# A change to a kernel

A Trainium2 kernel in raw Bass. Each change is traced through the code before it is run; then its result is given, and at the end why.

## The inputs

From the reference program:

~~~python
D_MODEL = 1024
BATCH = 1
SEQ = 512
DEPTH = 2
N_MIXERS = 2
QK_DIM = 64
V_DIM = 2 * QK_DIM
N_HEADS = D_MODEL // V_DIM
ROPE_DIM = QK_DIM // 4
ROPE_THETA = 500000.0
Q_BLOCK = 128
POOL_WINDOWS = (2, 4, 8, 16)
N_POOL_GROUPS = len(POOL_WINDOWS)
POOL_GROUP = D_MODEL // N_POOL_GROUPS
D_FF = 4 * D_MODEL
EPS = 1e-6
LAMBDA_STD = 0.1
kernel_name = "hybrid_diffattn_multiscale_pool_encoder"
_drawn_inputs = setup_inputs
def setup_inputs(seed: int = 0) -> dict:
    key = jax.random.key(seed)
    ks = jax.random.split(key, 20)
    n_attn = (DEPTH + N_MIXERS - 1) // N_MIXERS
    n_pool = DEPTH // N_MIXERS
    f32 = jnp.float32
    nrm = lambda k, shape, s: jax.random.normal(k, shape, f32) * s
    x = jax.random.normal(ks[0], (BATCH, SEQ, D_MODEL), f32)
    offsets = jax.random.randint(ks[1], (BATCH, 1), 0, 4096, dtype=jnp.int32)
    positions = (offsets + jnp.arange(SEQ, dtype=jnp.int32)[None, :]).astype(jnp.int32)
    return {
        "x": x,
        "positions": positions,
        "norm_mix": 1.0 + nrm(ks[2], (DEPTH, D_MODEL), 0.05),
        "norm_mlp": 1.0 + nrm(ks[3], (DEPTH, D_MODEL), 0.05),
        "attn_w_qkv": nrm(ks[4], (n_attn, D_MODEL, 3 * D_MODEL), D_MODEL ** -0.5),
        "attn_w_o": nrm(ks[5], (n_attn, N_HEADS * V_DIM, D_MODEL), (N_HEADS * V_DIM) ** -0.5),
        "attn_q_gain": 1.0 + nrm(ks[6], (n_attn, QK_DIM), 0.05),
        "attn_k_gain": 1.0 + nrm(ks[7], (n_attn, QK_DIM), 0.05),
        "attn_lam_q1": nrm(ks[8], (n_attn, QK_DIM), LAMBDA_STD),
        "attn_lam_k1": nrm(ks[9], (n_attn, QK_DIM), LAMBDA_STD),
        "attn_lam_q2": nrm(ks[10], (n_attn, QK_DIM), LAMBDA_STD),
        "attn_lam_k2": nrm(ks[11], (n_attn, QK_DIM), LAMBDA_STD),
        "attn_sub_gain": 1.0 + nrm(ks[12], (n_attn, V_DIM), 0.05),
        "pool_w": nrm(ks[13], (n_pool, N_POOL_GROUPS, POOL_GROUP, POOL_GROUP), POOL_GROUP ** -0.5),
        "pool_scale": 0.5 + nrm(ks[14], (n_pool, D_MODEL), 0.05),
        "mlp_w1": nrm(ks[15], (DEPTH, D_MODEL, D_FF), D_MODEL ** -0.5),
        "mlp_w2": nrm(ks[16], (DEPTH, D_FF, D_MODEL), D_FF ** -0.5),
    }
def setup_inputs(seed=0):
    import zlib
    import numpy as np
    out = dict(_drawn_inputs(seed))
    spreads = {}
    factors = {'attn_lam_k1': 8.0, 'attn_lam_q2': 8.0}
    for name, (base, spread) in spreads.items():
        noise = np.random.default_rng([zlib.crc32(name.encode()), seed]).standard_normal(out[name].shape)
        drawn = base * np.exp(spread * noise) if base else spread * noise
        out[name] = __import__('jax').numpy.asarray(drawn.astype(out[name].dtype))
    for name, factor in factors.items():
        out[name] = (out[name] * factor).astype(out[name].dtype)
    return out
~~~

## The kernel

This version passes the check below. Parts that the changes do not touch are left out, as marked.

~~~python
import math
from contextlib import ExitStack
import numpy as np
import concourse.bass as bass
from concourse import mybir
F32 = mybir.dt.float32
F32R = mybir.dt.float32r
I32 = mybir.dt.int32
ALU = mybir.AluOpType
ACT = mybir.ActivationFunctionType
AX = mybir.AxisListType
P = 128
D = 1024
S = 512
DFF = 4096
QK = 64
VD = 128
NH = D // VD
ROPE = QK // 4
HALF = ROPE // 2
THETA = 500000.0
WINDOWS = (2, 4, 8, 16)
NG = len(WINDOWS)
GW = D // NG
EPS = 1e-6
NC = D // P
NT = S // P
BANK = 512
SLAB = 8 * BANK
PIECE = SLAB // 4
FB = 512
NB = DFF // FB
CH = FB // P
LAMBDA_INIT = 0.8 - 0.6 * math.exp(-0.3 * 0)
PAD = max(WINDOWS) // 2
BW = P + 2 * PAD
STEPS = NH * NT
PROJ = ((0, 0), (1, 0), (2, 0), (0, 1), (1, 1), (2, 1))
AHEAD = 3
F_V, F_WO, F_X = 8, 12, 20
def filler_steps():
    at = {(u // 2, u % 2): u * 11 // 16 for u in range(2 * F_V)}
    at |= {(F_V + u // 2, u % 2): 11 + u * 7 // 8 for u in range(2 * (F_WO - F_V))}
    at |= {(F_WO, 0): 18, (F_WO + 1, 0): 19, (F_WO, 1): 22, (F_WO + 1, 1): 22}
    at |= {(F_WO + 2 + u // 2, u % 2): 23 + u * 11 // 12 for u in range(2 * (NC - 2))}
    at |= {(F_X + k, u): STEPS + 2 + k // 3 for k in range(NC) for u in range(2)}
    return at
FILL = filler_steps()
TAKE = {f: FILL[f, 1] + 1 for f in range(F_X)}
TAKE |= {f: max(TAKE[f], TAKE[F_V - 1] + 2) for f in range(F_V, F_WO)}
SPLIT = {4: (0, 1, 2, 3), 5: (6, 7, 8, 9), 6: (11, 12, 13, 14), 7: (19, 21, 23, 25)}
LAST = STEPS + 6
def turns():
    seq = [(-1, "q", 0), (-1, "k", 0)]
    for i in range(2, LAST):
        h, phase = divmod(i, NT)
        if i - 2 < STEPS:
            seq.append((i, "map", i - 2))
        if phase == 1 and h + 1 < NH:
            seq.append((i, "q", h + 1))
        if phase == 2 and h + 1 < NH:
            seq.append((i, "k", h + 1))
        if phase == 0 and 0 <= h - 2 < NH:
            seq.append((i, "o", h - 2))
    seq.insert(2, (1, "q", 1))
    return seq
TURNS = turns()
TURN_NO = {(what, n): k for k, (_, what, n) in enumerate(TURNS)}
EXTRA = {step: (what, n) for step, what, n in TURNS if what != "map" and step >= 0}
WO0 = 6
MLP0 = WO0 + 2
POOLS = MLP0 + 2 * NB
MLP1 = POOLS + 1
NSLAB = MLP1 + 2 * NB
MLP_SLAB = (MLP0, MLP1)
Y_MLP = (16, 16 + 8 * NB)
def build_trunk(nc, x, positions, norm_mix, norm_mlp, w_qkv, w_o, q_gain, k_gain, lam_q1, lam_k1,
                lam_q2, lam_k2, sub_gain, pool_w, pool_scale, w1, w2, out):
    ctx = ExitStack()
    with ctx:
        cursor = [-(-nc.sbuf_base // 32) * 32]
        def at(name, shape, dt, offset):
            return nc.alloc_sbuf_tensor_at("s_" + name, shape, dt, offset=offset)
        def size(shape):
            n = 4
            for k in shape[1:]:
                n *= k
            return -(-n // 32) * 32
        def sb(name, shape, dt=F32):
            t = at(name, shape, dt, cursor[0])
            cursor[0] += size(shape)
            return t
        def region(kbytes):
            base = cursor[0]
            cursor[0] += kbytes * 1024
            return base
        def inside(base, *wanted):
            made = []
            for name, shape, dt in wanted:
                made.append(at(name, shape, dt, base))
                base += size(shape)
            return made
        def sem(name):
            return ctx.enter_context(nc.semaphore(name))
# ... lines 105 to 115 left out
        x_again, y_part = inside(h_region, ("x_again", [P, NT, D], F32), ("y_part", [P, NC, S], F32))
# ... lines 117 to 176 left out
        bank = [ctx.enter_context(nc.psum_tensor(f"bank{k}", [P, BANK], F32)) for k in range(8)]
# ... lines 178 to 186 left out
        w_lo_done = sem("w_lo_done")
        consts = sem("consts")
        cols_filled = sem("cols_filled")
        cols_ready = sem("cols_ready")
        sq_done = sem("sq_done")
        v_done = sem("v_done")
        r_done = sem("r_done")
        hn_done = sem("hn_done")
        x_turned = sem("x_turned")
        x_added = sem("x_added")
        x_again_loaded = [sem(f"x_again_loaded{k}") for k in range(NT)]
        hn_turned = sem("hn_turned")
        h_hi_done = sem("h_hi_done")
        h_lo_done = sem("h_lo_done")
        proj_done = sem("proj_done")
        qk_copied = sem("qk_copied")
        qk_squared = sem("qk_squared")
        qk_v_done = sem("qk_v_done")
        qk_r_done = sem("qk_r_done")
# ... lines 206 to 219 left out
        turn_kept = sem("turn_kept")
# ... lines 221 to 227 left out
        y_ready = sem("y_ready")
        y_added = sem("y_added")
# ... lines 230 to 242 left out
        zz_done = sem("zz_done")
# ... lines 244 to 254 left out
        def wait_used(eng, s):
# ... lines 256 to 259 left out
            elif s < MLP0:
                eng.wait_ge(y_ready, NC * (s - WO0 + 1))
            elif s == POOLS:
                eng.wait_ge(zn_ready, NG)
            else:
                layer = int(s > POOLS)
                j, down = divmod(s - MLP_SLAB[layer], 2)
                if down:
                    eng.wait_ge(y_ready, Y_MLP[layer] + NC * (j + 1))
                else:
                    eng.wait_ge(h1_ready, CH * (NB * layer + j + 1))
        def f32(ap):
            return ap.bitcast(F32)
        def turn_dst(what, n):
            if what == "map":
                return aT_hi[:, n % 2, :], aT_lo[:, n % 2, :]
            if what == "o":
                return oT[n][:, 0, :], oT[n][:, 1, :]
            return qkT_hi[n % 2][:, "qk".index(what), :], qkT_lo[n % 2][:, "qk".index(what), :]
        def piece(slab, k):
            if slab < WO0:
                n0 = PROJ[slab][0] * D + PROJ[slab][1] * BANK
                return w_qkv.rearrange("(c p) n -> p c n", p=P)[:, 2 * k:2 * k + 2, n0:n0 + BANK]
            if slab < MLP0:
                return w_o.rearrange("(c p) n -> p c n", p=P)[:, 4 * (slab - WO0) + k, :]
            assert slab == POOLS
            return pool_w[k].rearrange("(c p) n -> p c n", p=P)
        def w1_piece(layer, j, k):
            return w1[layer].rearrange("(c p) n -> p c n", p=P)[:, 2 * k:2 * k + 2, bass.ds(j * FB, FB)]
        def w2_piece(layer, j, k):
            return w2[layer].rearrange("(b k p) n -> p k b n", p=P, k=CH)[:, k, bass.ds(j, 1), :]
# ... lines 291 to 297 left out
            def load(slab, k, src, width=PIECE):
                sp.wait_ge(w_lo_done, slab * 4 + (k - 3))
                dst = raw[k][:, 0:width]
                if len(src.shape) == 3:
                    dst = dst.rearrange("p (a b) -> p a b", a=src.shape[1])
                sp.dma_start(dst, src).then_inc(raw_loaded[k], 16)
# ... lines 304 to 330 left out
        def _(pool):
            g = nc.gpsimd
            links = [0]
            def link(ins):
                links[0] += 1
                ins.then_inc(pool_chain, 1)
                pool.wait_ge(pool_chain, links[0])
# ... lines 338 to 346 left out
            T = [ropet[:, n, :] for n in range(16)]
            ang, whole, rem, low, turns_, part, cnt = T[4], T[5], T[6], T[7], T[8], T[9], T[10]
            MAGIC = 1.5 * 2.0 ** 23
            TWO_PI = 2.0 * math.pi
            LIMIT = 3.1415925
            def round_to(dst, src, scale=1.0):
                link(g.tensor_scalar(dst, src, scale, MAGIC, ALU.mult, ALU.add))
                link(g.tensor_scalar(dst, dst, -MAGIC, None, ALU.add))
            def split12(c):
                m, e = math.frexp(c)
                a = math.ldexp(round(m * 2 ** 12), e - 12)
                return a, float(np.float32(c - a))
            def axpy(dst, c, a, b, scaled=T[12]):
                link(g.tensor_scalar(scaled, a, c, None, ALU.mult))
                link(g.tensor_tensor(dst, scaled, b, ALU.add))
            def angle_digits():
                pool.wait_ge(pos_loaded, 16)
                link(g.tensor_copy(posf[:], posi[:]))
                link(g.tensor_tensor(ang.rearrange("p (t i) -> p t i", i=HALF),
                                     posf[:].unsqueeze(2).to_broadcast([P, NT, HALF]),
                                     inv_freq[:].unsqueeze(1).to_broadcast([P, NT, HALF]), ALU.mult))
                round_to(whole, ang, 2.0 ** -20)
                axpy(rem, -2.0 ** 20, whole, ang)
                round_to(part, rem, 2.0 ** -8)
                axpy(low, -2.0 ** 8, part, rem)
            def fraction(dst, count, unit):
                frac = unit / TWO_PI
                c_a, c_b = split12(frac - round(frac))
                link(g.tensor_scalar(dst, count, c_a, None, ALU.mult))
                round_to(cnt, dst)
                link(g.tensor_tensor(dst, dst, cnt, ALU.subtract))
                axpy(dst, c_b, count, dst)
            def angle_turns():
                link(g.tensor_tensor(turns_, turns_, T[11], ALU.add))
                round_to(cnt, turns_)
                link(g.tensor_tensor(turns_, turns_, cnt, ALU.subtract))
            def less_turns(x_, count, scaled):
                round_to(count, x_, 1.0 / TWO_PI)
                for part_pi in split12(TWO_PI):
                    axpy(x_, -part_pi, count, x_, scaled)
            def angle_reduced():
                less_turns(low, cnt, T[12])
                axpy(low, TWO_PI, turns_, low)
                for n, shift in enumerate((0.0, math.pi / 2)):
                    link(g.tensor_scalar(T[n], low, shift, None, ALU.add))
                less_turns(ropet[:, 0:2, :], ropet[:, 12:14, :], ropet[:, 14:16, :])
                g.tensor_scalar(ropet[:, 0:2, :], ropet[:, 0:2, :], LIMIT, -LIMIT, ALU.min, ALU.max)\
                    .then_inc(rope_reduced, 1)
            def rope_tables():
                pool.wait_ge(rope_act, 1)
                pool.wait_ge(rope_loaded, 16 * 2)
                for n in range(2):
                    for table, src in ((rope_s[n], T[2]), (rope_c[n], T[3])):
                        sv = src.rearrange("p (t i) -> p t i", i=HALF)
                        for hf in range(2):
                            gb = rope_g[:, n:n + 1, hf * HALF:(hf + 1) * HALF].to_broadcast([P, NT, HALF])
                            link(g.tensor_tensor(table[:, :, hf * HALF:(hf + 1) * HALF], sv, gb, ALU.mult))
                g.memset(st_r[:, 7:8], 0.0).then_inc(rope_ready, 1)
# ... lines 405 to 417 left out
            def qk_square(n):
                pool.wait_ge(qk_copied, n + 1)
                if n >= 2:
                    pool.wait_ge(qk_v_done, n - 1)
                g.tensor_tensor(qsq[n % 2][:], qs[n % 4][:], qs[n % 4][:], ALU.mult).then_inc(qk_squared, 1)
            def qk_root(n):
                pool.wait_ge(qk_v_done, n + 1)
                if n >= 2:
                    pool.wait_ge(qk_ready, n - 1)
                g.tensor_tensor(qk_r[:, n % 2, :], qk_v[:, n % 2, :], minus_half[:], ALU.pow)\
                    .then_inc(qk_r_done, 1)
            def turn_lo(what, n):
                k = TURN_NO[what, n]
                hi, lo = turn_dst(what, n)
                pool.wait_ge(turn_kept, k + 1)
                g.tensor_tensor(lo, turn_raw[:, k % 2, :], f32(hi), ALU.subtract).then_inc(turn_lo_done, 1)
            qk_square(0)
# ... lines 435 to 465 left out
            def norm(m):
                for c in range(NC):
# ... lines 468 to 473 left out
                    if c >= 2:
                        pool.wait_ge(n_summed, (NC - 1) * m + c - 1)
                    g.tensor_tensor(nsum[:], first, nsq[:, c % 2, :], ALU.add).then_inc(n_summed, 1)
                pool.wait_ge(n_v, m + 1)
                g.tensor_tensor(st_r[:, 0:NT], st_v[:, 0:NT], minus_half[:, 0:NT], ALU.pow).then_inc(n_r, 1)
# ... lines 479 to 501 left out
        def _(act):
            a = nc.scalar
            act.dma_start(g_bc[:], norm_mix[0].partition_broadcast(P)).then_inc(small_loaded, 16)
            with nc.allow_non_contiguous_dma("positions, 2 KB"):
                act.dma_start(posi[:], positions.rearrange("a (t p) -> p (a t)", p=P)).then_inc(pos_loaded, 16)
            def split_hi(s, k, slot, width=PIECE, free=None):
                act.wait_ge(raw_loaded[k], s * 16 + 16)
                if free is not None:
                    free()
                else:
                    wait_used(act, s - 2)
                a.activation(w_hi[slot][:, k * width:(k + 1) * width], raw[k][:, 0:width], ACT.Copy)\
                    .then_inc(w_hi_done, 1)
            def input_squares(t):
                act.wait_ge(x_loaded[t], 16)
                if t >= 2:
                    act.wait_ge(hn_turned, 2 * (t - 1))
                a.activation(hn[:, t % 2, :], x_nat[:, t, :], ACT.Square, accum_out=st_ss[:, t:t + 1])\
                    .then_inc(sq_done, 1)
            def h_hi(n):
                t, half = n // 2, n % 2
                act.wait_ge(hn_turned, n + 1)
                a.activation(hT_hi[:, 4 * half:4 * half + 4, t * P:(t + 1) * P],
                             bank[4 + n % 4][:].rearrange("p (c t) -> p c t", c=4), ACT.Copy)\
                    .then_inc(h_hi_done, 1)
# ... lines 527 to 538 left out
            def qk_copy(n, src, tile):
                act.wait_ge(proj_done, tile + 1)
                if n >= 4:
                    act.wait_ge(qk_ready, n - 3)
                a.activation(qs[n % 4][:], src[:], ACT.Copy).then_inc(qk_copied, 1)
            def v_hi_part(half, t, src, tile):
                act.wait_ge(proj_done, tile + 1)
                if half:
                    act.wait_ge(qk_ready, 4 * NT)
                a.activation(val_hi[half][:, t, :], src[:], ACT.Copy).then_inc(v_hi_done, 1)
            def keep_turn(what, n):
                k = TURN_NO[what, n]
                hi, _ = turn_dst(what, n)
                act.wait_ge(turned, k + 1)
                scale = 1.0
                if what == "map":
                    if n >= 2:
                        act.wait_ge(pv_done, n - 1)
                elif what == "o":
                    scale = sub_col[:, 0:1]
                else:
                    if n >= 2:
                        act.wait_ge(scored, NT * (n - 1))
                    scale = qk_col[:, 0:1] if what == "q" else qk_col[:, 1:2]
                a.activation(hi, bank[4][:], ACT.Copy, scale=scale).then_inc(turn_hi_done, 1)
                if k >= 2:
                    act.wait_ge(turn_lo_done, k - 1)
                a.activation(turn_raw[:, k % 2, :], bank[4][:], ACT.Copy, scale=scale).then_inc(turn_kept, 1)
            for t in range(NT):
                split_hi(1, t, 1)
# ... lines 569 to 595 left out
            def exps(i):
                act.wait_ge(max_done, i + 1)
                if i >= 2:
                    act.wait_ge(turned, TURN_NO["map", i - 2] + 1)
                for m in range(2):
                    a.activation(probs[i % 2][:, m, :], bank[2 * (i % 2) + m][:], ACT.Exp,
                                 bias=nmax[:, i % 2, m:m + 1],
                                 accum_out=lsum[:, i % 2, m:m + 1]).then_inc(exp_done, 1)
            for i in range(LAST + 1):
                if i - 1 in EXTRA:
                    keep_turn(*EXTRA[i - 1])
                if i >= 7 and (i - 7) % NT == 0:
                    h = (i - 7) // NT
                    act.wait_ge(pv_done, NT * h + NT)
                    if h >= 2:
                        act.wait_ge(turned, TURN_NO["o", h - 2] + 1)
                    a.activation(oc[:, h % 2, :], bank[5][:], ACT.Copy).then_inc(o_copied, 1)
                if 2 <= i < STEPS + 2:
                    keep_turn("map", i - 2)
                if i < STEPS:
                    exps(i)
                for f in range(F_X):
                    if TAKE[f] == i and f < F_V:
                        qk_copy(2 * NT + f, bank[6 + f % 2], NT * AHEAD + f)
                    elif TAKE[f] == i and f < F_WO:
                        v_hi_part(1, f - F_V, bank[6 + f % 2], NT * AHEAD + f)
                    elif TAKE[f] == i:
                        c = f - F_WO
                        act.wait_ge(y_ready, c + 1)
                        a.activation(y_part[:, c, :], bank[6 + f % 2][:], ACT.Copy).then_inc(y_added, 1)
                for s, steps in SPLIT.items():
                    for k in range(4):
                        if steps[k] == i:
                            split_hi(s, k, s % 2)
            def norm_tile(m, c):
                done, count = ((y_added, 2 * NC), (y_added, Y_MLP[1]), (pool_added, NC))[m]
                act.wait_ge(done, count - NC + c + 1)
                a.activation(hT_hi[:, c, :], xT[:, c, :], ACT.Copy, scale=gcol[:, m, c:c + 1]).then_inc(n_hi, 1)
                if m or c >= 2:
                    act.wait_ge(n_summed, (NC - 1) * m + (max(1, c - 2) if c >= 2 else 0))
                a.activation(nsq[:, c % 2, :], xT[:, c, :], ACT.Square).then_inc(n_squared, 1)
            for k in range(4):
# ... lines 638 to 640 left out
            def spread_copy(m):
                act.wait_ge(n_spread, m + 1)
                a.activation(r_bc[:], bank[6][:], ACT.Copy).then_inc(n_rbc, 1)
            def up_phase(s, slot, b, after_split=None):
                def split(f):
                    split_hi(s + 1, f, 1 - slot, free=lambda: act.wait_ge(y_ready, b * NC + Y_MLP[0]))
                if after_split is not None:
                    for f in range(CH):
                        split(f)
                    after_split()
                for f in range(CH):
                    if after_split is None:
                        split(f)
                    act.wait_ge(z_done, b * CH + (f + 1))
                    a.activation(uT_hi[:, f, :], z[:, f % 2, :], ACT.Square).then_inc(u_hi_done, 1)
                    a.activation(zz[:, f % 2, :], z[:, f % 2, :], ACT.Square).then_inc(zz_done, 1)
            def down_phase(s, slot, b, width=PIECE):
                for k in range(4):
                    split_hi(s + 1, k, 1 - slot, width, free=lambda: act.wait_ge(h1_ready, b * CH + CH))
            for layer in range(2):
                base = MLP_SLAB[layer]
                slot = base % 2
                if layer:
                    for c in range(NC):
                        norm_tile(1, c)
                    def pool_hi(gi):
                        act.wait_ge(zn_ready, gi + 1)
                        if gi >= 2:
                            act.wait_ge(pooled, 2 * (gi - 1))
                        for t in range(NT):
                            a.activation(zn_hi[:, gi % 2, t, :], bank[2 * gi + t // 2][:, t % 2 * GW:(t % 2 + 1) * GW],
                                         ACT.Copy, scale=st_r[:, t:t + 1]).then_inc(zn_hi_done, 1)
                    split_hi(MLP1, 0, MLP1 % 2)
                    split_hi(MLP1, 1, MLP1 % 2)
# ... lines 675 to 698 left out
        def _(dve):
            v = nc.vector
            links = [0]
            def link(ins):
                links[0] += 1
                ins.then_inc(dve_chain, 1)
                dve.wait_ge(dve_chain, links[0])
            v.memset(qk_col[:], 1.0).then_inc(cols_filled, 1)
            def input_norm(t):
                dve.wait_ge(sq_done, t + 1)
                v.tensor_scalar(st_v[:, t:t + 1], st_ss[:, t:t + 1], 1.0 / D, EPS, ALU.mult, ALU.add)\
                    .then_inc(v_done, 1)
                dve.wait_ge(r_done, t + 1)
                if t >= 2:
                    dve.wait_ge(hn_turned, 2 * (t - 1))
                v.scalar_tensor_tensor(hn[:, t % 2, :], x_nat[:, t, :], st_r[:, t:t + 1], g_bc[:],
                                       ALU.mult, ALU.mult).then_inc(hn_done, 1)
            def h_lo(n):
                t, half = n // 2, n % 2
                dve.wait_ge(h_hi_done, n + 1)
                dst = slice(4 * half, 4 * half + 4), slice(t * P, (t + 1) * P)
                v.tensor_tensor(hT_lo[:, dst[0], dst[1]], bank[4 + n % 4][:].rearrange("p (c t) -> p c t", c=4),
                                f32(hT_hi[:, dst[0], dst[1]]), ALU.subtract).then_inc(h_lo_done, 1)
            def split_lo(s, k, slot, width=PIECE):
                if isinstance(s, int):
                    dve.wait_ge(w_hi_done, 4 * s + k + 1)
                else:
                    dve.wait_ge(w_hi_done, s * 4 + (k + 1))
                cols = slice(k * width, (k + 1) * width)
                v.tensor_tensor(w_lo[slot][:, cols], raw[k][:, 0:width], f32(w_hi[slot][:, cols]), ALU.subtract)\
                    .then_inc(w_lo_done, 1)
# ... lines 730 to 742 left out
            def finish_columns():
                dve.wait_ge(lam_act, 1)
                link(v.tensor_tensor(neg_lam[:], lam_e[:, 1:2], lam_e[:, 0:1], ALU.subtract))
                link(v.tensor_scalar(neg_lam[:], neg_lam[:], -LAMBDA_INIT, None, ALU.add))
                dve.wait_ge(gains_loaded, 16 * 9)
                link(v.tensor_scalar(sub_col[:], sub_col[:], 1.0 - LAMBDA_INIT, None, ALU.mult))
                v.tensor_scalar(qk_col[:, 0:1], qk_col[:, 0:1], 1.0 / math.sqrt(QK), None, ALU.mult)\
                    .then_inc(cols_ready, 1)
            def qk_sum(n):
                dve.wait_ge(qk_squared, n + 1)
                if n >= 2:
                    dve.wait_ge(qk_r_done, n - 1)
                link(v.tensor_reduce(qk_ss[:, n % 2, :], qsq[n % 2][:].rearrange("p (g d) -> p g d", d=QK), AX.X, ALU.add))
                v.tensor_scalar(qk_v[:, n % 2, :], qk_ss[:, n % 2, :], 1.0 / QK, EPS, ALU.mult, ALU.add)\
                    .then_inc(qk_v_done, 1)
# ... lines 758 to 774 left out
            def v_lo_part(half, t, src):
                dve.wait_ge(v_hi_done, NT * half + t + 1)
                v.tensor_tensor(val_lo[half][:, t, :], src[:], f32(val_hi[half][:, t, :]), ALU.subtract)\
                    .then_inc(v_lo_done, 1)
# ... lines 779 to 793 left out
            def maxima(i):
                dve.wait_ge(scored, i + 1)
                if i >= 2:
                    dve.wait_ge(exp_done, 2 * (i - 1))
                for m in range(2):
                    last = v.tensor_reduce(nmax[:, i % 2, m:m + 1], bank[2 * (i % 2) + m][:], AX.X, ALU.max,
                                           negate=True)
                last.then_inc(max_done, 1)
            def combine(i):
                q = i % 2
                dve.wait_ge(exp_done, 2 * i + 2)
                link(v.reciprocal(rl[:, q, :], lsum[:, q, :]))
                v.tensor_copy(rl0[:, i:i + 1], rl[:, q, 0:1])
                link(v.scalar_tensor_tensor(mixc[:, q, :], lsum[:, q, 0:1], neg_lam[:, 0:1], rl[:, q, 1:2],
                                            ALU.mult, ALU.mult))
                v.scalar_tensor_tensor(probs[q][:, 0, :], probs[q][:, 1, :], mixc[:, q, :], probs[q][:, 0, :],
                                       ALU.mult, ALU.add).then_inc(a_done, 1)
            for i in range(LAST + 1):
                for f in range(F_V, F_WO):
                    if TAKE[f] + 1 == i:
                        v_lo_part(1, f - F_V, bank[6 + f % 2])
                if i < STEPS:
                    maxima(i)
                if 1 <= i <= STEPS:
                    combine(i - 1)
                if i >= 7 and (i - 7) % NT == 0:
                    h = (i - 7) // NT
                    mine = rl0[:, NT * h:NT * h + NT]
# ... lines 822 to 825 left out
                    if h:
                        dve.wait_ge(o_normed, h)
                    v.tensor_scalar(o_v[:], o_sq[:], 1.0 / VD, EPS, ALU.mult, ALU.add).then_inc(o_v_done, 1)
                for f in range(F_V):
                    if TAKE[f] + 1 == i:
                        qk_sum(2 * NT + f)
                    if TAKE[f] + 2 == i:
                        qk_norm(2 * NT + f)
                for s, steps in SPLIT.items():
                    for k in range(4):
                        if steps[k] + 1 == i:
                            split_lo(s, k, s % 2)
                for c in range(NC):
                    if FILL[F_X + c, 1] + 1 == i:
                        dve.wait_ge(y_added, c + 1)
                        dve.wait_ge(x_turned, c + 1)
                        v.tensor_tensor(y_part[:, c, :], y_part[:, c, :], bank[6 + c % 2][:], ALU.add)\
                            .then_inc(x_added, 1)
            def add_y(t, c, src, old=None):
                old = xT if old is None else old
                dve.wait_ge(y_ready, t + 1)
                dve.wait_ge(y_added, t - (NC - 1))
                v.tensor_tensor(xT[:, c, :], old[:, c, :], src, ALU.add).then_inc(y_added, 1)
            def down_phase(s, slot, y0, width=PIECE, last=False):
                for k in range(4):
                    if not last:
                        split_lo(s + 1, k, 1 - slot, width)
                    for c in (2 * k, 2 * k + 1):
                        add_y(y0 + c, c, bank[4 + c % 4][:])
                        if width != PIECE and c:
                            norm_lo(1, c - 1)
                if width != PIECE:
                    norm_lo(1, NC - 1)
            def norm_lo(m, c):
                dve.wait_ge(n_hi, NC * m + c + 1)
                v.scalar_tensor_tensor(hT_lo[:, c, :], xT[:, c, :], gcol[:, m, c:c + 1], f32(hT_hi[:, c, :]),
                                       ALU.mult, ALU.subtract).then_inc(n_lo, 1)
            dve.wait_ge(x_added, NC)
            dve.wait_ge(pv_done, STEPS)
            for k in range(4):
                split_lo(MLP0, k, MLP0 % 2)
                for c in (2 * k, 2 * k + 1):
                    add_y(NC + c, c, bank[c][:], y_part)
                    if c:
                        norm_lo(0, c - 1)
            norm_lo(0, NC - 1)
            def norm_v(m):
                dve.wait_ge(n_stat, m + 1)
                v.tensor_scalar(st_v[:, 0:NT], bank[7][:, 0:NT], 1.0 / D, EPS, ALU.mult, ALU.add).then_inc(n_v, 1)
            def norm_diag(m, n):
                dve.wait_ge(n_r, m + 1)
                v.tensor_tensor(z[:, 0, :].rearrange("p (t q) -> p t q", t=NT), ident[:].unsqueeze(1).to_broadcast([P, NT, P]),
                                st_r[:, 0:NT].unsqueeze(2).to_broadcast([P, NT, P]), ALU.mult).then_inc(n_diag, 1)
            def up_phase(s, slot, b, after_split=None):
                if after_split is not None:
                    for f in range(CH):
                        split_lo(s + 1, f, 1 - slot)
                    after_split()
                for f in range(CH):
                    if after_split is None:
                        split_lo(s + 1, f, 1 - slot)
                    dve.wait_ge(h1_ready, b * CH + f + 1)
                    v.scalar_tensor_tensor(z[:, f % 2, :], bank[f][:], 0.0, r_bc[:], ALU.max, ALU.mult)\
                        .then_inc(z_done, 1)
                    dve.wait_ge(zz_done, b * CH + (f + 1))
                    v.tensor_tensor(uT_lo[:, f, :], zz[:, f % 2, :], f32(uT_hi[:, f, :]), ALU.subtract)\
                        .then_inc(u_lo_done, 1)
            for layer in range(2):
                base = MLP_SLAB[layer]
                slot = base % 2
                if layer:
                    def pool_lo(gi):
                        for t in range(NT):
                            dve.wait_ge(zn_hi_done, NT * gi + (t | 1) + 1)
                            if gi >= 2:
                                dve.wait_ge(pooled, 2 * (gi - 1))
                            v.scalar_tensor_tensor(zn_lo[:, gi % 2, t, :],
                                                   bank[2 * gi + t // 2][:, t % 2 * GW:(t % 2 + 1) * GW],
                                                   st_r[:, t:t + 1], f32(zn_hi[:, gi % 2, t, :]),
                                                   ALU.mult, ALU.subtract).then_inc(zn_lo_done, 1)
                    def pool_add(c):
                        dve.wait_ge(pooled, c + 1)
                        link(v.scalar_tensor_tensor(zz[:, c % 2, :], bank[c][:], gcol[:, 3, c:c + 1],
                                                    inv_cnt[:, c // 2, :], ALU.mult, ALU.mult))
                        v.tensor_tensor(xT[:, c, :], xT[:, c, :], zz[:, c % 2, :], ALU.add).then_inc(pool_added, 1)
                        if c:
                            norm_lo(2, c - 1)
# ... lines 913 to 931 left out
                def stats():
                    norm_v(m)
                    norm_diag(m, layer)
                    dve.wait_ge(n_rbc, layer + 1)
# ... lines 936 to 941 left out
        def _(pe):
            def mm(o, lhsT, rhs, start=False, stop=False, **kw):
                return nc.tensor.matmul(o, lhsT, rhs, start=start, stop=stop, **kw)
            def three(o, lh, ll, rh, rl_, start, stop):
                mm(o, lh, rh, start=start)
                mm(o, lh, rl_)
                return mm(o, ll, rh, stop=stop)
            pe.wait_ge(consts, 3)
            def turn_hn(t):
                pe.wait_ge(hn_done, t + 1)
                for half in range(2):
                    n = 2 * t + half
                    if n >= 4:
                        pe.wait_ge(h_lo_done, n - 3)
                    for c in range(4):
                        last = nc.tensor.transpose(bank[4 + n % 4][:, c * P:(c + 1) * P],
                                                   hn[:, t % 2, (4 * half + c) * P:(4 * half + c + 1) * P], ident[:])
                    last.then_inc(hn_turned, 1)
            def project(tile, dst, pieces=range(4)):
                s, t = divmod(tile, NT)
                hi, lo = w_hi[s % 2], w_lo[s % 2]
                for c in range(2 * pieces[0], 2 * pieces[-1] + 2):
                    if t == 0 and c % 2 == 0:
                        pe.wait_ge(w_lo_done, 4 * s + c // 2 + 1)
                    if s == 0 and c % 4 == 0:
                        pe.wait_ge(h_lo_done, 2 * t + c // 4 + 1)
                    cols = slice(t * P, (t + 1) * P)
                    last = three(dst[:], hT_hi[:, c, cols], hT_lo[:, c, cols],
                                 hi[:, c * BANK:(c + 1) * BANK], lo[:, c * BANK:(c + 1) * BANK],
                                 c == 0, c == NC - 1)
                if pieces[-1] == 3:
                    last.then_inc(proj_done, 1)
            def turn(what, n):
# ... lines 975 to 985 left out
                if k:
                    pe.wait_ge(turn_kept, k)
                else:
                    pe.wait_ge(h_lo_done, 2 * NT)
# ... lines 990 to 1030 left out
                    last = three(bank[5][:, t * P:(t + 1) * P], aT_hi[:, i % 2, keys], aT_lo[:, i % 2, keys],
                                 val_hi[half][:, k, cols], val_lo[half][:, k, cols], k == 0, k == NT - 1)
                last.then_inc(pv_done, 1)
            def filler(f, half):
                dst = bank[6 + f % 2]
                if half == 0:
                    g = f - 2
                    if 0 <= g < F_V:
                        pe.wait_ge(qk_copied, 2 * NT + g + 1)
                    elif F_V <= g < F_WO:
                        pe.wait_ge(v_lo_done, NT + g - F_V + 1)
                    elif F_WO <= g < F_X:
                        pe.wait_ge(y_added, g - F_WO + 1)
                    elif g >= F_X:
                        pe.wait_ge(x_added, g - F_X + 1)
                if f < F_WO:
                    project(NT * AHEAD + f, dst, (2 * half, 2 * half + 1))
                elif f < F_X:
                    c = f - F_WO
                    for k in (2 * half, 2 * half + 1):
                        if c == 0:
                            pe.wait_ge(w_lo_done, 4 * WO0 + k + 1)
                            pe.wait_ge(turn_lo_done, TURN_NO["o", k] + 1)
                        cols = slice(k * D + c * P, k * D + (c + 1) * P)
                        last = three(dst[:], w_hi[WO0 % 2][:, cols], w_lo[WO0 % 2][:, cols], oT[k][:, 0, :],
                                     oT[k][:, 1, :], k == 0, k == 3)
                    if half:
                        last.then_inc(y_ready, 1)
                else:
                    c = f - F_X
# ... lines 1061 to 1064 left out
                    if half:
                        last.then_inc(x_turned, 1)
            def w_o_rest(cs, ks):
                s = WO0 + 1
                for c in cs:
                    for k in ks:
                        if c == 0:
                            pe.wait_ge(w_lo_done, 4 * s + k + 1)
                            pe.wait_ge(turn_lo_done, TURN_NO["o", 4 + k] + 1)
                        cols = slice(k * D + c * P, k * D + (c + 1) * P)
                        last = three(bank[c][:], w_hi[s % 2][:, cols], w_lo[s % 2][:, cols], oT[4 + k][:, 0, :],
                                     oT[4 + k][:, 1, :], k == 0, k == 3)
                    if ks[-1] == 3:
                        last.then_inc(y_ready, 1)
            pe.wait_ge(v_lo_done, NT)
            for i in range(LAST):
# ... lines 1081 to 1091 left out
                if i == STEPS + 3:
                    pe.wait_ge(exp_done, 2 * STEPS)
                    w_o_rest(range(4), (0, 1, 2))
                if i in EXTRA:
                    turn(*EXTRA[i])
            def down(slot, y0, rhs_hi, rhs_lo, first_w, rhs_wait, after_pair=None):
                for pair in range(NC // 2):
                    for ks in ((0, 1, 2), (3,)):
                        for c in (2 * pair, 2 * pair + 1):
                            if ks[0] == 0:
                                if not isinstance(y0, int) or y0 + c >= 4:
                                    pe.wait_ge(y_added, y0 + (c - 3))
                            for k in ks:
                                if pair == 0 and c == 0:
# ... lines 1106 to 1110 left out
                            if ks[0] == 3:
                                last.then_inc(y_ready, 1)
                    if after_pair is not None:
                        after_pair(pair)
            def up_part(slot, f, c):
                cols = slice(c * FB + f * P, c * FB + (f + 1) * P)
                last = three(bank[f][:], w_hi[slot][:, cols], w_lo[slot][:, cols], hT_hi[:, c, :], hT_lo[:, c, :],
                             c == 0, c == NC - 1)
                if c == NC - 1:
                    last.then_inc(h1_ready, 1)
            def up(slot, b, first_w):
                for f in range(CH):
                    pe.wait_ge(z_done, b * CH + (f - 3))
                    for c in range(NC):
                        if f == 0 and c % 2 == 0:
                            pe.wait_ge(w_lo_done, first_w + (c // 2 + 1))
                        up_part(slot, f, c)
            def first_up(layer, slot, first_w):
                m = 2 * layer
                for c in range(NC):
                    pe.wait_ge(n_lo, NC * m + c + 1)
                    if c % 2 == 0:
                        pe.wait_ge(w_lo_done, first_w + c // 2 + 1)
                    for f in range(min(c + 1, CH - 1)):
                        for c2 in range(c + 1) if f == c else (c,):
                            up_part(slot, f, c2)
                stat(m)
                for c in range(NC):
                    if c == NC // 2:
                        spread(layer)
                    up_part(slot, CH - 1, c)
            w_o_rest(range(4), (3,))
            pe.wait_ge(turn_kept, len(TURNS))
            pe.wait_ge(x_added, NC)
            w_o_rest(range(4, NC), (0, 1, 2, 3))
            def stat(m):
                pe.wait_ge(n_summed, (NC - 1) * (m + 1))
                for t in range(NT):
                    last = mm(bank[7][:, t:t + 1], nsum[:, t * P:(t + 1) * P], ones[:, 0:1], start=True, stop=True)
                last.then_inc(n_stat, 1)
            def spread(n):
                pe.wait_ge(n_diag, n + 1)
                mm(bank[6][:], ones[:], z[:, 0, :], start=True, stop=True).then_inc(n_spread, 1)
            def turn_out(pair):
                if pair == 0:
                    pe.wait_ge(z_done, 2 * NB * CH)
                    return
                for c in (2 * pair - 2, 2 * pair - 1):
                    pe.wait_ge(y_added, Y_MLP[1] + NC * (NB - 1) + c + 1)
                    if c >= 4:
                        pe.wait_ge(out_kept, c - 3)
                    for t in range(NT):
                        last = nc.tensor.transpose(bank[c % 4][:, t * P:(t + 1) * P], xT[:, c, t * P:(t + 1) * P], ident[:])
                    last.then_inc(out_turned, 1)
            for layer in range(2):
                base = MLP_SLAB[layer]
                slot = base % 2
                if layer:
# ... lines 1169 to 1182 left out
                    def windows(c):
                        gi = c // 2
                        for t in range(NT):
                            b0, b1 = max(t * P - PAD, 0), min(t * P + P + PAD, S)
                            c0 = b0 - (t * P - PAD)
                            rhs = band[:, gi, t, c0:c0 + b1 - b0]
                            zc = slice(c % 2 * P, (c % 2 + 1) * P)
                            mm(bank[c][:, b0:b1], zn_hi[:, gi % 2, t, zc], rhs, start=t == 0, skip_group_check=True)
                            last = mm(bank[c][:, b0:b1], zn_lo[:, gi % 2, t, zc], rhs, stop=t == NT - 1,
                                      skip_group_check=True)
                        last.then_inc(pooled, 1)
                    pe.wait_ge(z_done, NB * CH)
                    pool_map(0, range(NT)).then_inc(zn_ready, 1)
                    pool_map(1, range(NT)).then_inc(zn_ready, 1)
                    pe.wait_ge(y_added, Y_MLP[1])
                    stat(1)
                    pool_map(2, range(NT)).then_inc(zn_ready, 1)
# ... lines 1200 to 1208 left out
                with pe.Fori(0, NB - 1) as j:
                    down(1 - slot, j * NC + Y_MLP[layer], lambda k: uT_hi[:, k, :], lambda k: uT_lo[:, k, :],
                         j * 8 + 4 * (base + 1),
                         lambda k: pe.wait_ge(u_lo_done, j * CH + (NB * CH * layer + k + 1)))
                    up(slot, j + (NB * layer + 1), j * 8 + 4 * (base + 2))
                down(1 - slot, NC * (NB - 1) + Y_MLP[layer], lambda k: uT_hi[:, k, :], lambda k: uT_lo[:, k, :],
                     4 * (base + 2 * NB - 1),
                     lambda k: pe.wait_ge(u_lo_done, CH * (NB - 1) + NB * CH * layer + k + 1),
                     turn_out if layer else None)
            turn_out(NC // 2)
_INS = ["x", "positions", "norm_mix", "norm_mlp", "attn_w_qkv", "attn_w_o", "attn_q_gain", "attn_k_gain",
        "attn_lam_q1", "attn_lam_k1", "attn_lam_q2", "attn_lam_k2", "attn_sub_gain", "pool_w", "pool_scale",
        "mlp_w1", "mlp_w2"]
_ONE_LAYER = {"attn_w_qkv", "attn_w_o", "attn_q_gain", "attn_k_gain", "attn_lam_q1", "attn_lam_k1",
              "attn_lam_q2", "attn_lam_k2", "attn_sub_gain", "pool_w", "pool_scale"}
def kernel(**inputs):
# ... lines 1225 to 1228 left out
    for name in _INS:
        a = np.ascontiguousarray(inputs[name])
        arrays[f"in_{name}"] = a
        ap = nc.dram_tensor(f"in_{name}", a.shape, mybir.dt.from_np(a.dtype), kind="ExternalInput").ap()
        args.append(ap[0] if name in _ONE_LAYER else ap)
    args.append(nc.dram_tensor("out", (1, S, D), F32, kind="ExternalOutput").ap())
# ... lines 1235 to 1238 left out
~~~

## The check

Each version is built for the chip and then run in the instruction-level simulator with its race detector on. The run must end, and the outputs must be finite and agree with the reference within bounds. A version can fail by a data race, a semaphore race, a deadlock, NaN or inf, wrong values, a read of memory that it has not written, or a refusal by the build. The simulator fills memory that was never written with NaN and refuses most reads of bytes that still belong to an earlier tile.

## Change 1, to the kernel above

~~~diff
--- before.py
+++ after.py
@@ -37,17 +37,16 @@
 STEPS = NH * NT
 PROJ = ((0, 0), (1, 0), (2, 0), (0, 1), (1, 1), (2, 1))
 AHEAD = 3
-F_V, F_WO, F_X = 8, 12, 20
+F_V, F_X, F_WO, F_END = 8, 12, 20, 28
 def filler_steps():
     at = {(u // 2, u % 2): u * 11 // 16 for u in range(2 * F_V)}
-    at |= {(F_V + u // 2, u % 2): 11 + u * 7 // 8 for u in range(2 * (F_WO - F_V))}
-    at |= {(F_WO, 0): 18, (F_WO + 1, 0): 19, (F_WO, 1): 22, (F_WO + 1, 1): 22}
-    at |= {(F_WO + 2 + u // 2, u % 2): 23 + u * 11 // 12 for u in range(2 * (NC - 2))}
-    at |= {(F_X + k, u): STEPS + 2 + k // 3 for k in range(NC) for u in range(2)}
+    at |= {(F_V + u // 2, u % 2): 11 + u * 7 // 8 for u in range(2 * (F_X - F_V))}
+    at |= {(F_X + k, u): 18 + k // 2 for k in range(NC) for u in range(2)}
+    at |= {(F_WO + u // 2, u % 2): 22 + u * 3 // 4 for u in range(2 * NC)}
     return at
 FILL = filler_steps()
-TAKE = {f: FILL[f, 1] + 1 for f in range(F_X)}
-TAKE |= {f: max(TAKE[f], TAKE[F_V - 1] + 2) for f in range(F_V, F_WO)}
+TAKE = {f: FILL[f, 1] + 1 for f in range(F_END)}
+TAKE |= {f: max(TAKE[f], TAKE[F_V - 1] + 2) for f in range(F_V, F_X)}
 SPLIT = {4: (0, 1, 2, 3), 5: (6, 7, 8, 9), 6: (11, 12, 13, 14), 7: (19, 21, 23, 25)}
 LAST = STEPS + 6
 def turns():
@@ -193,7 +192,7 @@
         r_done = sem("r_done")
         hn_done = sem("hn_done")
         x_turned = sem("x_turned")
-        x_added = sem("x_added")
+        x_kept = sem("x_kept")
         x_again_loaded = [sem(f"x_again_loaded{k}") for k in range(NT)]
         hn_turned = sem("hn_turned")
         h_hi_done = sem("h_hi_done")
@@ -602,6 +601,10 @@
                                  bias=nmax[:, i % 2, m:m + 1],
                                  accum_out=lsum[:, i % 2, m:m + 1]).then_inc(exp_done, 1)
             for i in range(LAST + 1):
+                for f in range(F_X, F_WO):
+                    if TAKE[f] == i:
+                        act.wait_ge(x_turned, f - F_X + 1)
+                        a.activation(y_part[:, f - F_X, :], bank[6 + f % 2][:], ACT.Copy).then_inc(x_kept, 1)
                 if i - 1 in EXTRA:
                     keep_turn(*EXTRA[i - 1])
                 if i >= 7 and (i - 7) % NT == 0:
@@ -617,12 +620,8 @@
                 for f in range(F_X):
                     if TAKE[f] == i and f < F_V:
                         qk_copy(2 * NT + f, bank[6 + f % 2], NT * AHEAD + f)
-                    elif TAKE[f] == i and f < F_WO:
+                    elif TAKE[f] == i:
                         v_hi_part(1, f - F_V, bank[6 + f % 2], NT * AHEAD + f)
-                    elif TAKE[f] == i:
-                        c = f - F_WO
-                        act.wait_ge(y_ready, c + 1)
-                        a.activation(y_part[:, c, :], bank[6 + f % 2][:], ACT.Copy).then_inc(y_added, 1)
                 for s, steps in SPLIT.items():
                     for k in range(4):
                         if steps[k] == i:
@@ -809,7 +808,7 @@
                 v.scalar_tensor_tensor(probs[q][:, 0, :], probs[q][:, 1, :], mixc[:, q, :], probs[q][:, 0, :],
                                        ALU.mult, ALU.add).then_inc(a_done, 1)
             for i in range(LAST + 1):
-                for f in range(F_V, F_WO):
+                for f in range(F_V, F_X):
                     if TAKE[f] + 1 == i:
                         v_lo_part(1, f - F_V, bank[6 + f % 2])
                 if i < STEPS:
@@ -835,12 +834,13 @@
                     for k in range(4):
                         if steps[k] + 1 == i:
                             split_lo(s, k, s % 2)
-                for c in range(NC):
-                    if FILL[F_X + c, 1] + 1 == i:
-                        dve.wait_ge(y_added, c + 1)
-                        dve.wait_ge(x_turned, c + 1)
-                        v.tensor_tensor(y_part[:, c, :], y_part[:, c, :], bank[6 + c % 2][:], ALU.add)\
-                            .then_inc(x_added, 1)
+                for f in range(F_WO, F_END):
+                    if TAKE[f] == i:
+                        c = f - F_WO
+                        dve.wait_ge(x_kept, c + 1)
+                        dve.wait_ge(y_ready, c + 1)
+                        v.tensor_tensor(y_part[:, c, :], y_part[:, c, :], bank[6 + f % 2][:], ALU.add)\
+                            .then_inc(y_added, 1)
             def add_y(t, c, src, old=None):
                 old = xT if old is None else old
                 dve.wait_ge(y_ready, t + 1)
@@ -860,7 +860,6 @@
                 dve.wait_ge(n_hi, NC * m + c + 1)
                 v.scalar_tensor_tensor(hT_lo[:, c, :], xT[:, c, :], gcol[:, m, c:c + 1], f32(hT_hi[:, c, :]),
                                        ALU.mult, ALU.subtract).then_inc(n_lo, 1)
-            dve.wait_ge(x_added, NC)
             dve.wait_ge(pv_done, STEPS)
             for k in range(4):
                 split_lo(MLP0, k, MLP0 % 2)
@@ -881,15 +880,27 @@
                     for f in range(CH):
                         split_lo(s + 1, f, 1 - slot)
                     after_split()
-                for f in range(CH):
-                    if after_split is None:
-                        split_lo(s + 1, f, 1 - slot)
+                def hidden(f):
                     dve.wait_ge(h1_ready, b * CH + f + 1)
+                    if after_split is not None and f >= 2:
+                        dve.wait_ge(zz_done, b * CH + (f - 1))
                     v.scalar_tensor_tensor(z[:, f % 2, :], bank[f][:], 0.0, r_bc[:], ALU.max, ALU.mult)\
                         .then_inc(z_done, 1)
+                def hidden_lo(f):
                     dve.wait_ge(zz_done, b * CH + (f + 1))
                     v.tensor_tensor(uT_lo[:, f, :], zz[:, f % 2, :], f32(uT_hi[:, f, :]), ALU.subtract)\
                         .then_inc(u_lo_done, 1)
+                if after_split is None:
+                    for f in range(CH):
+                        split_lo(s + 1, f, 1 - slot)
+                        hidden(f)
+                        hidden_lo(f)
+                else:
+                    hidden(0)
+                    for f in range(1, CH):
+                        hidden(f)
+                        hidden_lo(f - 1)
+                    hidden_lo(CH - 1)
             for layer in range(2):
                 base = MLP_SLAB[layer]
                 slot = base % 2
@@ -1037,15 +1048,15 @@
                     g = f - 2
                     if 0 <= g < F_V:
                         pe.wait_ge(qk_copied, 2 * NT + g + 1)
-                    elif F_V <= g < F_WO:
+                    elif F_V <= g < F_X:
                         pe.wait_ge(v_lo_done, NT + g - F_V + 1)
-                    elif F_WO <= g < F_X:
+                    elif F_X <= g < F_WO:
+                        pe.wait_ge(x_kept, g - F_X + 1)
+                    elif g >= F_WO:
                         pe.wait_ge(y_added, g - F_WO + 1)
-                    elif g >= F_X:
-                        pe.wait_ge(x_added, g - F_X + 1)
-                if f < F_WO:
+                if f < F_X:
                     project(NT * AHEAD + f, dst, (2 * half, 2 * half + 1))
-                elif f < F_X:
+                elif f >= F_WO:
                     c = f - F_WO
                     for k in (2 * half, 2 * half + 1):
                         if c == 0:
@@ -1127,22 +1138,20 @@
                         up_part(slot, f, c)
             def first_up(layer, slot, first_w):
                 m = 2 * layer
+                wide = CH - 1 if layer else 1
                 for c in range(NC):
                     pe.wait_ge(n_lo, NC * m + c + 1)
                     if c % 2 == 0:
                         pe.wait_ge(w_lo_done, first_w + c // 2 + 1)
-                    for f in range(min(c + 1, CH - 1)):
+                    for f in range(min(c + 1, wide)):
                         for c2 in range(c + 1) if f == c else (c,):
                             up_part(slot, f, c2)
                 stat(m)
-                for c in range(NC):
-                    if c == NC // 2:
+                rest = [(f, c) for f in range(wide, CH) for c in range(NC)]
+                for n, (f, c) in enumerate(rest):
+                    if n == NC // 2:
                         spread(layer)
-                    up_part(slot, CH - 1, c)
-            w_o_rest(range(4), (3,))
-            pe.wait_ge(turn_kept, len(TURNS))
-            pe.wait_ge(x_added, NC)
-            w_o_rest(range(4, NC), (0, 1, 2, 3))
+                    up_part(slot, f, c)
             def stat(m):
                 pe.wait_ge(n_summed, (NC - 1) * (m + 1))
                 for t in range(NT):
~~~

### Trace

1. The diff, hunk by hunk.
 - Constants: the fillers become F_V=8, F_X=12, F_WO=20, F_END=28, so the x transposes now precede the first half of w_o. `FILL` and `TAKE` are rebuilt.
 - Semaphores: `x_added` is replaced by `x_kept`.
 - ACT loop: gains a copy bank 6/7 -> `y_part` with `x_kept`, and loses the copy that incremented `y_added`.
 - DVE loop: the `v_lo` range is renamed. The add into `y_part` now waits `x_kept` and `y_ready`, and increments `y_added`.
 - DVE: `dve.wait_ge(x_added, NC)` is removed.
 - DVE `up_phase`: split into `hidden` and `hidden_lo`, reordered where `after_split` is given.
 - PE `filler`: new waits and branches.
 - PE `first_up`: gains `wide` and `rest`. Four statements after it go: `w_o_rest(range(4), (3,))`, two waits, and `w_o_rest(range(4, NC), (0, 1, 2, 3))`.

2. New schedule.
 - `(F_X + k, u): 18 + k // 2` puts f=12,13 at 18 and f=18,19 at 21, so TAKE is 19 to 22.
 - `22 + u * 3 // 4` puts f=20 at (22,22), f=21 at (23,24), f=22 at (25,25), and f=27 at (32,33). TAKE[20]=23 and TAKE[27]=34.
 - LAST is 38, so every trip exists in the ACT and DVE loops.

3. Are banks 6 and 7 freed before reuse?
 - f=12 waits `v_lo_done` 4+10-8+1=7 and f=13 waits 8.
 - f=14 waits `x_kept` 1, and f=19 waits `x_kept` 6.
 - f=20 waits `x_kept` 7, f=21 waits 8, f=22 waits `y_added` 1, and f=27 waits 6.
 - Each wait names the reader of filler f-2 in the same bank. The readers use the same f as PE, so `6 + f % 2` names the bank that was written.

4. Could f=13 at step 18 hang on v_lo of f=11?
 - FILL[11,1]=17 and TAKE[11]=18, so ACT makes v_hi in trip 18 and DVE makes v_lo at the head of trip 19, before `maxima(19)`.
 - ACT trip 18 needs `turned` for map 16 and `max_done` 19, both from PE step 18.
 - The order inside a PE step is in left-out lines, so whether those come before the fillers stays open and no fault is charged here.

5. Is `y_part` written before it is read, and are old readers of its bytes gone?
 - ACT writes `y_part[:, c]` after `x_turned` c+1. DVE adds after `x_kept` c+1 and `y_ready` c+1.
 - `y_part` lies in `h_region`. Its other tenants, apart from `x_again`, are unprinted, but the projections that read hT end with f=11 on PE, before f=12. The Trainium skill's page on TensorE states that matmuls start and complete in program order, so `x_turned` also covers those reads.
 - The x_again loads and the PE wait for them are left out.
 - The operands are legal: ScalarE reads PSUM, and VectorE takes one PSUM input and one SBUF input.

6. What does `y_added` count now? DVE increments it 8 times for the first half. `add_y(NC + c, c, bank[c][:], y_part)` then waits `y_added` >= c+1. The old wait on `x_added` was there because the x add followed the y copy. Now `y_added` is itself the add on the same DVE, so its removal loses nothing.

7. Does the reordered `up_phase` overwrite z or zz?
 - Order with `after_split`: h0, h1, lo0, h2, lo1, h3, lo2, lo3.
 - h2 overwrites z[0] and waits `zz_done` b*4+1, which ACT posts after both of its reads of z[0]. h3 waits b*4+2.
 - ACT zz(2) overwrites zz[0] after `z_done` 3, posted by h2, which is behind lo0 in the VectorE queue. The PSUM page calls that queue strict FIFO.
 - lo0 needs `zz_done` 1, which follows from h0 alone. No cycle appears here.

8. `first_up` for layer 0 with wide=1.
 - Trip c=0 waits `n_lo` 1 and does bank 0. Trips 1 to 7 also do only f=0.
 - Then `stat`, followed by 24 `rest` entries with `spread` at n=4. That gives 32 `up_part` calls, each pair once, and four `h1_ready` increments.
 - Banks 1 to 3 are written after `n_lo` 8, when DVE has read them all. The order is sound, provided `n_lo` ever rises.

9. What remains of the second half of w_o after the four statements go?
 - The surviving printed call is `w_o_rest(range(4), (0, 1, 2))` at `i == STEPS + 3`.
 - Inside it, the increment is under `if ks[-1] == 3:`. With ks=(0,1,2) the last element is 2, so this call posts no `y_ready`.
 - The removed calls posted 4 (c=0..3 with ks ending in 3) and 4 (c=4..7).

10. Might another place supply those 8? The count in the passing code closes this. `Y_MLP[0]` is 16, made of 8 from `if half: last.then_inc(y_ready, 1)` in the w_o fillers plus the 8 from `w_o_rest`. Left-out lines are unchanged, and the diff adds no call of `w_o_rest`. The filler branch `elif f >= F_WO` still covers exactly c=0..7 and 8 increments, over w_o's first slab only (`w_hi[WO0 % 2]`, `oT[k]`, k=0..3). So `y_ready` stops at 8 when the attention loop ends.

11. Who waits for more?
 - DVE: after `split_lo(MLP0, 0, ...)`, `add_y(8, 0, ...)` executes `dve.wait_ge(y_ready, t + 1)` with t=8, that is 9. DVE stops there.
 - ACT: `norm_tile(0, 0)` waits `y_added` >= 16-8+0+1=9, which only that `add_y` would post. `n_hi` stays 0.
 - PE: `first_up(0, ...)` begins with `pe.wait_ge(n_lo, 1)`. `n_lo` comes from DVE `norm_lo(0, 0)`, behind the blocked `add_y`.
 - The next `y_ready` increments are in `down`, which follows `first_up` and needs the blocked DVE's `z` and `uT_lo`.
 - ACT's splits in `up_phase` also wait `y_ready` >= `b * NC + Y_MLP[0]`, which is at least 16.
 The circle is closed: DVE waits for PE, and PE waits for DVE.

12. Could something else be met earlier? Banks 0 to 3 get partial sums at step 35 after `exp_done` 64, with no DVE read before the blocked wait. No unordered pair turned up in steps 3 to 8. A missed ordering in unseen lines (step 4) would most likely also be a hang.

13. Weighing: the lost `w_o_rest` calls leave `y_ready` at 8 against a wait for 9, certain on every schedule. No wrong value can reach the output, since the output lies behind that wait. The forecast is a deadlock right after the attention loop.

Verdict before the run: it deadlocks (chance of passing: 3 in 100).

### Result

The version deadlocked.

~~~text
DeadlockException: Deadlock detected!
simulate(): machine quiescent with 9 timeline(s) still parked — deadlock:
  Core 0: DVE waits for PE, PE waits for DVE.
  The program has branches, so an instruction said to be still to come may never run.
  Core 0: DVE is stuck at I-2924 (EventSemaphore, just before kernel.py:848): y_ready (Sem162) is 8 and must be >= 9. PE I-5513 (Matmult, kernel.py:955) would add 1, but comes 137 instructions after I-5340, where PE is stuck; 31 more instructions would add to it.
  Core 0: PE is stuck at I-5340 (EventSemaphore, just before kernel.py:955): n_lo (Sem165) is 0 and must be >= 1. DVE I-2930 (TensorScalarPtr, kernel.py:861) would add 1, but comes 4 instructions after I-2924, where DVE is stuck; 23 more instructions would add to it.
  Core 0: PL is stuck at I-847 (EventSemaphore, just before kernel.py:475): n_squared (Sem166) is 0 and must be >= 1. ACT I-1730 (Activation, kernel.py:635) would add 1, but comes 1 instruction after I-1729, where ACT is stuck; 23 more instructions would add to it.
  Core 0: SP is stuck at I-6595 (FusedRegOps, just before kernel.py:302): w_lo_done (Sem118) is 33 and must be >= 34. DVE I-2932 (TensorTensor, kernel.py:727) would add 1, but comes 5 instructions after I-2924, where DVE is stuck; 34 more instructions would add to it.
  Core 0: ACT is stuck at
~~~

## Trying a fix

Steps 9 to 11 found this fault. DVE holding `y_ready` at 8 against 9 is step 11's `add_y(8, 0, ...)`; PE holding `n_lo` at 0 is `first_up`. The lost `w_o_rest` calls must return, with `y_added` at `NC` guarding banks 6 and 7.

~~~diff
--- before.py
+++ after.py
@@ -1153,4 +1153,8 @@
                         spread(layer)
                     up_part(slot, f, c)
+            w_o_rest(range(4), (3,))
+            pe.wait_ge(turn_kept, len(TURNS))
+            pe.wait_ge(y_added, NC)
+            w_o_rest(range(4, NC), (0, 1, 2, 3))
             def stat(m):
                 pe.wait_ge(n_summed, (NC - 1) * (m + 1))
~~~

The calls raise `y_ready` from 8 to 16, which feeds every `add_y`. The eight loop adds on DVE post `y_added` 8 without needing these calls, and prove banks 6 and 7 read; `turn_kept` covers bank 4. The remaining risk is a fault hidden behind the deadlock, in the reordered `up_phase` or `first_up`. Their counts and z and zz guards appear sound, so a pass is likely. Chance of passing: 90 in 100.

The patched version passed the check.

The run confirms that the restored calls supply the missing `y_ready` increments, and that the reordered fillers, `up_phase` and `first_up` pass together; none was tested alone, and the patched version was not run on a chip. The patch cures the fault and gives up only the deletion. The forecast's "feeds every `add_y`" is false: 16 serves the first eight calls, and later ones need increments from `down`.

## Why change 1 failed

A wait whose remaining increments all lie behind waits that need its own waiter to go on is never met; the rule comes from the code. Before the change, `w_o_rest(range(4), (3,))` and `w_o_rest(range(4, NC), (0, 1, 2, 3))` stood ahead of `first_up` on PE and protected it. The Trainium skill's page on debugging hangs lists unsatisfiable semaphore waits as a cause, so a chip would hang too (not run).

The trace in hindsight. The deciding steps, 9 to 11, hold, and the run bore them out. The message's `w_lo_done` 33 agrees with the one `split_lo` of slab 8 already done (4*8+1).

Step 4 left the step-18 order open because PE's loop body is left out; the run passed that point, so that hang did not occur. Step 4 is wrong to say that `max_done` 19 comes from PE: DVE posts it in `maxima(18)`, after waiting for `scored` 19. Step 5 rested partly on unseen lines, and step 12's "most likely also be a hang" was a guess. The patched version keeps the reordered fillers, `up_phase` and `first_up` of steps 2 to 8.

To carry over. When an edit removes statements, recount every semaphore those statements incremented, including increments made conditionally inside called functions, against every later wait on it, constant base included.
